# A change to a kernel

A Trainium2 kernel in raw Bass. Each change is traced through the code before it is run; then its result is given, and at the end why.

## The inputs

From the reference program:

~~~python
D_MODEL = 1024
BATCH = 1
SEQ = 512
DEPTH = 2
MEM_LEN = 256
D_FF = 2816
D_CONV = 512
CONV_WIDTH = 31
D_SGU = 512
SGU_GROUPS = 4
SGU_CHUNK = 128
SGU_GROUP_DIM = D_SGU // SGU_GROUPS
NSA_HEADS = 8
NSA_KV_GROUPS = 2
NSA_HEADS_PER_GROUP = NSA_HEADS // NSA_KV_GROUPS
NSA_HEAD_DIM = 64
CMP_LEN = 32
CMP_STRIDE = 16
SEL_BLOCK = 64
TOP_N = 16
WINDOW = 512
Q_BLOCK = 128
X_HEADS = 4
X_HEAD_DIM = 128
N_BRANCHES = 3
NEG_INF = -1e30
FORCE_SCORE = 1e4
EPS = 1e-6
COLS_CONV = 2 * D_CONV
COLS_SGU = 2 * D_SGU
COLS_Q = NSA_HEADS * NSA_HEAD_DIM
COLS_KV = 3 * 2 * NSA_KV_GROUPS * NSA_HEAD_DIM
COLS_NSA_GATE = NSA_HEADS * 3
COLS_MERGE = N_BRANCHES * D_MODEL
IN_COLS = COLS_CONV + COLS_SGU + COLS_Q + COLS_KV + COLS_NSA_GATE + COLS_MERGE
SPLITS = [COLS_CONV,
          COLS_CONV + COLS_SGU,
          COLS_CONV + COLS_SGU + COLS_Q,
          COLS_CONV + COLS_SGU + COLS_Q + COLS_KV,
          COLS_CONV + COLS_SGU + COLS_Q + COLS_KV + COLS_NSA_GATE]
~~~

The reference program's inputs, by name, type and shape:

~~~text
x: float32 [1, 512, 1024]
mem: float32 [1, 256, 1024]
norm_ffn1: float32 [2, 1024]
ffn1_wi: float32 [2, 1024, 5632]
ffn1_wo: float32 [2, 2816, 1024]
norm_mix: float32 [2, 1024]
w_in: float32 [2, 1024, 6424]
conv_w: float32 [2, 31, 512]
conv_b: float32 [2, 512]
conv_ln_g: float32 [2, 512]
conv_ln_b: float32 [2, 512]
conv_out: float32 [2, 512, 1024]
sgu_norm: float32 [2, 512]
sgu_ws: float32 [2, 4, 128, 128]
sgu_b: float32 [2, 4, 128]
sgu_out: float32 [2, 512, 1024]
nsa_q_norm: float32 [2, 64]
nsa_k_norm: float32 [2, 3, 64]
cmp_pe: float32 [2, 2, 32, 64]
cmp_w1: float32 [2, 2, 2048, 64]
cmp_w2: float32 [2, 2, 64, 64]
nsa_out: float32 [2, 512, 1024]
w_out: float32 [2, 1024, 1024]
norm_xattn: float32 [2, 1024]
mem_norm: float32 [2, 1024]
xq: float32 [2, 1024, 512]
xkv: float32 [2, 1024, 1024]
xq_norm: float32 [2, 128]
xk_norm: float32 [2, 128]
xo: float32 [2, 512, 1024]
norm_ffn2: float32 [2, 1024]
ffn2_wi: float32 [2, 1024, 5632]
ffn2_wo: float32 [2, 2816, 1024]
~~~

## The kernel

This version passes the check below. Parts that the changes do not touch are left out, as marked.

~~~python
from contextlib import ExitStack
import concourse.bass as bass
from concourse import mybir
F32 = mybir.dt.float32
F32R = mybir.dt.float32r
BF16 = mybir.dt.bfloat16
ALU = mybir.AluOpType
ACT = mybir.ActivationFunctionType
AX_X = mybir.AxisListType.X
P = 128
EPS = 1e-6
NEG = -1e30
def trunk(nc, x, mem, norm_ffn1, ffn1_wi, ffn1_wo, norm_mix, w_in, conv_w, conv_b, conv_ln_g,
# ... lines 14 to 16 left out
    _, T, D = x.shape
    L = norm_ffn1.shape[0]
    M = mem.shape[1]
    F = ffn1_wo.shape[1]
    CONV_W, DC = conv_w.shape[1:]
    GROUPS, CHUNK = sgu_b.shape[1:]
    DS = sgu_norm.shape[1]
    DH = nsa_q_norm.shape[1]
# ... lines 25 to 32 left out
    KD = D // P
    KB = DC // P
    TT = T // P
    FT = F // P
# ... lines 37 to 40 left out
    PAIRS = HEADS // KVG
    NG = 3 * HEADS
    slope = [2.0 ** (-8.0 * (h + 1) / HEADS) for h in range(HEADS)]
    CH = [8, 8, FT - 16]
    FFN = 2 * FT + 3 * KD
    U_MIX = FFN
    U_CONV = U_MIX
    U_KV = U_CONV + 8
# ... lines 49 to 51 left out
    U_NG = U_Q1 + 1
    U_QP2 = U_NG + 2
# ... lines 54 to 57 left out
    U_XO = U_XQ + 4
    U_F2 = U_XO + 4
    U = U_F2 + FFN
    assert U % 4 == 0
    ctx = ExitStack()
    with ctx:
        def sb(name, shape, dt=F32):
            return ctx.enter_context(nc.sbuf_tensor(name, shape, dt))
# ... lines 66 to 68 left out
        xT = sb("xT", [P, KD, T])
# ... lines 70 to 75 left out
        qT = sb("qT", [P, 4, T])
# ... lines 77 to 83 left out
        tmp3 = sb("tmp3", [P, 3, T])
# ... lines 85 to 100 left out
        bdon = sb("bdon", [P, P])
# ... lines 102 to 115 left out
        g8 = sb("g8", [P, PAIRS + 1])
        islope = sb("islope", [P, PAIRS])
# ... lines 118 to 124 stand in the diff
        cacc = convb[:, 4 * TP:4 * TP + 4 * T].rearrange("p (j t) -> p j t", j=4)
        HL = CMP_LEN // 2
# ... lines 127 to 133 left out
        xnat = big[:, :].rearrange("p (a d) -> p a d", a=TT)
        sil, sr, hb = tmp3[:, 0, :], tmp3[:, 1, :], tmp3[:, 2, :]
# ... lines 136 to 149 left out
        ctab = convb[:, 0:4 * P].rearrange("p (a c) -> p a c", a=4)
        G_F1, G_MIX, G_X, G_MEM, G_F2 = 0, 8, 16, 24, 32
# ... lines 152 to 155 left out
        pg = ctx.enter_context(nc.psum_tensor("pg", [P, 4, T], F32))
        pA = ctx.enter_context(nc.psum_tensor("pA", [P, 4, T], F32))
        pS, pT, pO = pA[:, 0:2, :], pA[:, 2, :], pA[:, 3, :]
# ... lines 159 to 169 left out
            c = COLS[s % TT]
            return [(b, k) for b in range(2) for k in range(c + 1)] + [(2, 0)]
# ... lines 172 to 179 stand in the diff
                order.append((i - 1, g))
                seq.append((i - 1, g))
            if i in EXTRA:
                order.append(EXTRA[i])
# ... lines 184 to 216 left out
        def sig(name, per_layer, lead=0):
            rises[name] = (per_layer, lead)
            return ctx.enter_context(nc.semaphore(name))
        def risen(s, layer, n):
            per_layer, lead = rises[s.name]
            return layer * per_layer + (lead + n)
# ... lines 223 to 226 left out
        evac = sig("evac", U, 8)
# ... lines 228 to 233 left out
        stat_rt = sig("stat_rt", 11)
# ... lines 235 to 241 stand in the diff
        cmp_act = sig("cmp_act", 1)
# ... lines 243 to 248 left out
        ng_in = sig("ng_in", 1)
        ng_sig = sig("ng_sig", 1)
# ... lines 251 to 257 left out
        sg_cp = sig("sg_cp", TT)
        sg_mm = sig("sg_mm", TT)
# ... lines 260 to 300 left out
        xo_l = sig("xo_l", 4)
# ... lines 302 to 319 stand in the diff
        pconst = ctx.enter_context(nc.semaphore("pconst"))
        block = ctx.enter_context(nc.Block())
# ... lines 322 to 325 left out
        def _(sp):
            for a in range(TT):
                sp.dma_start(xnat[:, a, :], x[0, a * P:(a + 1) * P, :]).then_inc(pro_ld, 16)
            def k_rows(w):
                return w.rearrange("(k p) c -> p k c", p=P)
            def unit(l, u, i, src, kt=KD):
                s = u % 2
                sp.wait_ge(split_l, risen(split_l, l, u - 1 + 4 * i))
                half = kt // 2
                for h in (1, 0):
                    sp.dma_start(raw[:, s, h * half:(h + 1) * half, :], src(h, half))\
                        .then_inc(landed[s], 16)
# ... lines 338 to 341 left out
            def at_col(w, c0, width=P):
                def src(h, half):
                    return k_rows(w)[:, h * half:(h + 1) * half, bass.ds(c0, width)]
                return src
# ... lines 346 to 351 stand in the diff
                for half in range(2):
                    r = slice(half * DH, (half + 1) * DH)
                    for i in range(2):
                        rows = cmp_w1[l][i].rearrange("(j d) e -> d j e", d=DH)
                        for x in range(2):
                            load_small(w1[i][x][r, :, :], rows[:, x * HL:(x + 1) * HL, :])
                        load_small(w2[r, i, :], cmp_w2[l][i])
            def ffn(l, u, wi, wo, before_last=None):
                ft = 0
                for ch, n in enumerate(CH):
                    if before_last and ch == len(CH) - 1:
                        before_last(l)
                    with sp.Fori(0, n // 2) as i:
                        for c in range(4):
                            a, b = divmod(c, 2)
                            c0 = i * (2 * P) + (b * F + (ft + a) * P)
                            unit(l, u + c, i, at_col(wi, c0))
                    u += 2 * n
                    rows_ = wo[ft * P:(ft + n) * P, :]
                    with sp.Fori(0, KD // 4) as i:
                        for c in range(4):
                            unit(l, u + c, i, at_col(rows_, i * (4 * P) + c * P), n)
                    u += KD
                    ft += n
            with sp.Fori(0, L) as l:
# ... lines 377 to 388 left out
                def pair_loads(u, j):
                    sp.wait_ge(split_l, risen(split_l, l, u - 1))
# ... lines 391 to 399 left out
                for i in range(2):
                    u = U_NG + i
                    sp.wait_ge(split_l, risen(split_l, l, u - 1))
# ... lines 403 to 414 left out
                for n in range(24):
# ... lines 416 to 418 left out
                    else:
                        sp.wait_ge(split_l, risen(split_l, l, u - 1))
# ... lines 421 to 427 left out
                    if n == 18:
                        sp.wait_ge(st_mm, risen(st_mm, l, NSTEP))
                        sp.dma_start(memn, mem[0].rearrange("(a p) d -> p a d", p=P))\
                            .then_inc(memld, 16)
                for u0, w, n in ((U_XKV, xkv[l], 8), (U_WO, w_out[l], 8), (U_XQ, xq[l], 4)):
                    with sp.Fori(0, n // 4) as i:
                        for c in range(4):
                            unit(l, u0 + c, i, at_col(w, i * (4 * P) + c * P))
# ... lines 436 to 439 left out
                for c in range(4):
                    unit(l, U_XO + c, 0, two_tiles(xo[l], 2 * c))
# ... lines 442 to 451 stand in the diff
            pool.sem_inc(split_l, risen(split_l, 0, 0))
            pool.memset(ident[:, :], 0.0)
            pool.memset(ones[:, :], 1.0)
            pool.memset(bdon[:, :], 0.0)
# ... lines 456 to 521 left out
        def _(pe):
            mm = pe.matmul
            def unit(l, u, i, kt, rh, rl, n=T, before=None, between=None):
                s = u % 4
                pe.wait_ge(split_l, risen(split_l, l, u + 1 + 4 * i))
                pe.wait_ge(evac, risen(evac, l, u - 3 + 4 * i))
                o = pg[:, s, 0:n]
                for k in range(kt):
                    if before:
                        before(k)
                    mm(o, wH[:, s, k, :], rh(k), start=(k == 0), stop=False)
                    if between:
                        between()
                    mm(o, wH[:, s, k, :], rl(k), start=False, stop=False)
                    if between:
                        between()
                    last = mm(o, wL[:, s, k, :], rh(k), start=False, stop=(k == kt - 1))
                    if k == kt - 1:
                        last.then_inc(unit_mm, 1)
                    if between:
                        between()
            def stat(l, s, weights, n=T):
                pe.wait_ge(stat_in, risen(stat_in, l, s + 1 if s < 6 else s))
                mm(pO[:, 0:n], weights[:, :], sacc[:, 0:n], start=True, stop=True)\
                    .then_inc(stat_mm, 1)
            def within(n, piece):
                done = [0]
                def between():
                    done[0] += 1
                    if done[0] == n:
                        piece()
                return between
            gH, gL = (lambda k: gxH[:, k, :]), (lambda k: gxL[:, k, :])
# ... lines 555 to 558 left out
            def ffn(l, u, f, n_norm, s_norm):
                ft = 0
                for ch, n in enumerate(CH):
                    first = 0
                    if ch == 0:
                        for c in range(4):
                            unit(l, u + c, 0, KD, gH, gL,
                                 before=norm_ready(l, n_norm) if c == 0 else None,
                                 between=within(14, lambda: stat(l, s_norm, ones))
                                 if c == 1 and s_norm else None)
                            if c == 1 and s_norm == 0:
                                stat(l, s_norm, ones)
                        first = 1
                    with pe.Fori(first, n // 2) as i:
                        for c in range(4):
                            unit(l, u + c, i, KD, gH, gL)
                    u += 2 * n
                    def hid(k):
                        pe.wait_ge(hid_l, risen(hid_l, l, f * FT + ft + k + 1))
# ... lines 578 to 583 stand in the diff
                return pe.transpose(dst, src, ident[0:k, 0:k])
# ... lines 585 to 587 left out
            for k in range(KD):
                if k >= 4:
                    pe.wait_ge(pro_cp, k - 4 + 1)
# ... lines 591 to 606 stand in the diff
                    pe.wait_ge(t_free, risen(t_free, l, n + 1))
                    pe.wait_ge(evac, risen(evac, l, U_KV + 4 + 2 * n))
# ... lines 609 to 618 stand in the diff
                for j in range(3, 8):
# ... lines 620 to 627 stand in the diff
                def cmp_ready(k):
# ... lines 629 to 632 left out
                unit(l, U_Q0, 0, KD, gH, gL, before=cmp_ready)
                for i in range(2):
                    for j in range(CMP_LEN):
                        for g in range(KVG):
                            r = slice(g * DH, (g + 1) * DH)
                            last = mm(pA[r, 2 + g, 32 * i:32 * i + NCMP],
# ... lines 639 to 659 left out
                for j in range(1, 8):
                    unit(l, U_SGU + j, 0, KD, gH, gL)
                    if j == 1:
                        stat(l, 4, bdon, NCMP)
                        v_rows(1)
                    if j == 2:
                        stat(l, 5, bdon)
                    if 3 <= j < 7:
                        v_squares(j - 3)
                unit(l, U_Q1, 0, KD, gH, gL)
                for i in range(2):
                    unit(l, U_NG + i, 0, 4, lambda k: gxH[:, 4 * i + k, :],
# ... lines 672 to 678 stand in the diff
                    last.then_inc(ng_tr, 1)
                def v_turned(c):
# ... lines 681 to 687 stand in the diff
                    for g in range(GROUPS):
                        last = turn(pT[:, g * P:(g + 1) * P], vG[:, g, c * P:(c + 1) * P])
                    last.then_inc(sg_tr, 1)
                def mixed(c):
                    pe.wait_ge(sg_cp, risen(sg_cp, l, c + 1))
                    if c == 0:
                        pe.wait_ge(stat_rt, risen(stat_rt, l, 8))
                    if c:
                        pe.wait_ge(sg_out, risen(sg_out, l, c))
                    for g in range(GROUPS):
                        last = mm(pO[:, g * P:(g + 1) * P], sq[:, c % 2, g * P:(g + 1) * P],
                                  wsT[:, g, :], start=True, stop=True)
                    last.then_inc(sg_mm, 1)
                def scores(key):
# ... lines 702 to 704 left out
                    if isinstance(key, str):
                        j = int(key[1:])
                        pe.wait_ge(q_ok, risen(q_ok, l, j + 1))
# ... lines 708 to 722 left out
                def t_bank(key):
# ... lines 724 to 726 left out
                    else:
                        pe.wait_ge(sg_cp, risen(sg_cp, l, TT))
# ... lines 729 to 776 left out
                def branch(n, between=None):
# ... lines 778 to 783 left out
                    unit(l, branch_unit_of(n), 0, KB, lambda k: hH[:, BR[br] + k, :],
                         lambda k: hL[:, BR[br] + k, :], before=ready if n % 8 == 0 else None,
                         between=between)
                def opening(p):
                    if p in (0, 3, 6, 10):
                        v_turned((0, 3, 6, 10).index(p))
                    if p in (5, 9, 12, 15):
# ... lines 791 to 797 stand in the diff
                    if p == 13:
                        scores((0, 1))
                def attention(i, p):
# ... lines 801 to 803 left out
                    elif i in EXTRA and p == 3 * EXTRA_AT[i]:
                        middle(EXTRA[i], {"q2": 8, "mean": 9, "var": 10, "q3": 11}[EXTRA[i]])
                    elif p in (1, 8):
                        if i < NS:
                            scores((i, p // 8))
                    elif p == 16:
# ... lines 810 to 813 left out
                def every(step, piece):
                    done = [0]
                    def between():
# ... lines 817 to 820 left out
                between = every(4, opening)
# ... lines 822 to 825 left out
                for i in range(1, NS + 1):
                    between = every(2, lambda p: attention(i, p))
# ... lines 828 to 845 left out
                def xv_turned(i):
                    pe.wait_ge(evac, risen(evac, l, U_XKV + 6 + 2 * i))
# ... lines 848 to 888 left out
                def x_scores(h):
# ... lines 890 to 893 left out
                    pe.wait_ge(evac, risen(evac, l, U_XQ + h + 1))
# ... lines 895 to 925 left out
                for j in range(4):
                    unit(l, U_XQ + j, 0, KD, lambda k: xnorm_tile(hH, gxH, k),
                         lambda k: xnorm_tile(hL, gxL, k),
                         before=norm_ready(l, 2) if j == 0 else None,
                         between=every(3, lambda p: beside_queries(j, p)))
                def xo_tile(m, ks):
                    s, at = (U_XO + m // 2) % 4, m % 2 * 4
                    o = pg[:, (U_XO + m) % 4, :]
                    if ks[0] == 0:
                        pe.wait_ge(split_l, risen(split_l, l, U_XO + m // 2 + 1))
                        if m < 4:
                            pe.wait_ge(evac, risen(evac, l, U_XO + m - 3))
# ... lines 938 to 962 left out
                    xo_tile(m, range(4))
# ... lines 964 to 977 stand in the diff
            def copy(o, i, **kw):
                return act.activation(o, i, ACT.Copy, **kw)
            def split(l, u, i=0):
                s, n = u % 2, rows_of(u)
                act.wait_ge(landed[s], risen(landed[s], l, 32 * (u // 2 + 1) + 64 * i))
                if u in (U_F2, U_F2 + 1):
                    act.wait_ge(xo_mm, risen(xo_mm, l, 2 * (u - U_F2) + 2))
                elif u == U_F2 + 2:
# ... lines 986 to 988 left out
                copy(wH[:, u % 4, 0:n, :], raw[:, s, 0:n, :]).then_inc(split_h, 1)
            def ahead(l, u, i=0):
                if u + 3 < U + 2:
                    assert made[0] == u + 3
                    made[0] += 1
# ... lines 994 to 1000 stand in the diff
                    elif u0 == U_XO:
                        act.wait_ge(evac, risen(evac, l, u0 + k - 3))
                    elif u0 is None:
                        act.wait_ge(pro_cp, k + 1)
                    else:
                        act.wait_ge(evac, risen(evac, l, u0 + k + 1))
                    copy(dst(k), xT[:, k, :], scale=col(gain + k)).then_inc(gx_h, 1)
                def square(k):
                    act.wait_ge(sq_used, risen(sq_used, l, KD * n + k - 1))
                    act.activation(sq[:, k % 2, :], xT[:, k, :], ACT.Square).then_inc(sq_done, 1)
                if u0 is None:
                    for k in range(KD):
                        high(k)
                for k in range(KD):
                    if u0 is not None:
                        if u0 == U_XO:
# ... lines 1017 to 1024 stand in the diff
                    for k in range(KD):
                        square(k)
            def root(l, s, dst, scale, n=T):
# ... lines 1028 to 1052 stand in the diff
                          (conv_ln_g, P_LG), (conv_ln_b, P_LB), (sgu_norm, P_SG),
                          (xq_norm, P_XQ), (xk_norm, P_XK)):
                n = g.shape[1] // P
                act.dma_start(ctab[at:at + n, 0:L, :], g.rearrange("l (a b) -> a l b", b=P))\
                  .then_inc(pro_par, 16)
            for half in range(2):
                cols = slice(half * DH, (half + 1) * DH)
                for g, at in ((nsa_q_norm.rearrange("l (a c) -> a l c", a=1), P_NQ),
                              (nsa_k_norm.rearrange("l a c -> a l c"), P_NK),
                              (cmp_pe.rearrange("l i a c -> i a l c")[0], P_PE),
# ... lines 1063 to 1072 stand in the diff
            act.wait_ge(par_in, 1)
            norm(0, 0, G_F1, gx_tile, None)
            with act.Fori(0, L) as l:
# ... lines 1076 to 1078 left out
                ffn(l, 0, (1, G_MIX, gx_tile))
                def conv_gate(j):
                    act.wait_ge(evac, risen(evac, l, U_CONV + 2 * j + 2))
                    act.activation(sil, tb[:, 1, :], ACT.Sigmoid).then_inc(conv_sig, 1)
                ahead(l, U_CONV)
                ahead(l, U_CONV + 1)
# ... lines 1085 to 1103 left out
                for j in range(8):
# ... lines 1105 to 1111 left out
                    act.wait_ge(evac, risen(evac, l, U_SGU + j + 1))
                    dst = vG[:, j, :] if j < 4 else uG[:, j - 4, :]
                    act.activation(dst, tb[:, j % 2, :], ACT.Gelu_apprx_tanh).then_inc(gelu, 1)
# ... lines 1115 to 1124 left out
                def v_out(c):
                    act.wait_ge(sg_tr, risen(sg_tr, l, c + 1))
                    if c >= 2:
                        act.wait_ge(sg_mm, risen(sg_mm, l, c - 1))
                    copy(sq[:, c % 2, :], pT).then_inc(sg_cp, 1)
                def merge_gate(n):
                    t = tb[:, n % 2, :]
                    act.wait_ge(evac, risen(evac, l, gate_unit(n) + 1))
# ... lines 1133 to 1156 left out
                def turned_out(s, g):
# ... lines 1158 to 1163 left out
                    copy(pt[0:rows, n % RING, 0:m], pT[0:rows, 0:m]).then_inc(st_out, 1)
                def pair_high(j):
                    if j == 0:
                        copy(hH[:, BR["C"], :], qT[:, 0, :]).then_inc(c_h, 1)
                        return
                    act.wait_ge(pv, risen(pv, l, GRP[last_group(TT * j + TT - 1)] + 1))
                    copy(hH[:, BR["C"] + j, :], pO).then_inc(c_h, 1)
# ... lines 1171 to 1180 stand in the diff
                v_out(3)
                ahead(l, gate_unit(0))
                exps(0, 0)
                ahead(l, gate_unit(1))
                exps(0, 1)
                act.wait_ge(sg_out, risen(sg_out, l, TT))
                for k in range(KB):
                    copy(hH[:, BR["B"] + k, :], uG[:, k, :]).then_inc(br_h, 1)
                weighted(0)
                merge_gate(0)
                for i in range(1, NS + 1):
                    n = len(groups(i - 1))
                    if i == 5:
                        act.wait_ge(pv, risen(pv, l, GRP[last_group(3)] + 1))
                        copy(qT[:, 0, :], pO).then_inc(o_st, 1)
# ... lines 1196 to 1216 left out
                    ahead(l, gate_unit(i + 1))
# ... lines 1218 to 1224 left out
                        turned_out(i - 1, g)
# ... lines 1226 to 1232 stand in the diff
                        for k in range(KB):
# ... lines 1234 to 1239 left out
                def merged_high(m):
# ... lines 1241 to 1243 left out
                    copy(merged_tile(hH, gxH, m), mrg[:, m, :]).then_inc(m_h, 1)
# ... lines 1245 to 1282 left out
                def x_square(h):
                    act.wait_ge(evac, risen(evac, l, U_XQ + h + 1))
                    if h >= 2:
                        act.wait_ge(xst_mm, risen(xst_mm, l, XSTEP["z", h - 2] + 1))
                    act.activation(sq[:, h % 2, :], qT[:, h, :], ACT.Square).then_inc(x_sq, 1)
# ... lines 1288 to 1299 left out
                def x_turned_out(h, a):
# ... lines 1301 to 1303 left out
                    copy(xpt[:, a, :], pT).then_inc(xst_out, 1)
                def x_high(h):
                    act.wait_ge(xpv, risen(xpv, l, h + 1))
                    copy(hH[:, h, :], pO).then_inc(xo_h, 1)
# ... lines 1308 to 1324 left out
                ahead(l, U_XO)
# ... lines 1326 to 1335 left out
                x_high(3)
# ... lines 1337 to 1350 stand in the diff
            def ready(l, u, i=0):
                dve.wait_ge(unit_mm, risen(unit_mm, l, u + 1 + 4 * i))
                return pg[:, u % 4, :]
            def scaled(dst, l, u, by=None):
                bank = ready(l, u)
                return TTt(dst, bank, rstd[:, :] if by is None else by, ALU.mult).then_inc(evac, 1)
            def stat_given(s):
                dve.drain().then_inc(stat_in, 1)
            def root_of(l, s, dst, n=T):
                dve.wait_ge(stat_rt, risen(stat_rt, l, mm_index(s) + 1))
                dve.reciprocal(dst[:, 0:n], dst[:, 0:n])
                dve.drain()
            def norm(l, n, dH, dL, gain, update, late=False):
# ... lines 1364 to 1395 left out
            def residual(l, u, by):
                def update(k):
                    bank = ready(l, u + k)
                    STT(xT[:, k, :], bank, by, xT[:, k, :], ALU.mult, ALU.add).then_inc(evac, 1)
                return update
            def ffn(l, u, f, last_norm):
                ft = 0
                for ch, n in enumerate(CH):
                    with dve.Fori(0, n // 2) as i:
                        for c in range(2):
                            hid = f * FT + ft + c + 1 + 2 * i
                            bank = ready(l, u + 2 * c, i)
                            TTt(tb[:, 0, :], bank, rstd[:, :], ALU.mult).then_inc(evac, 1)
                            dve.wait_ge(silu, risen(silu, l, hid))
                            TTt(sr, sil, rstd[:, :], ALU.mult)
                            dve.drain()
                            bank = ready(l, u + 2 * c + 1, i)
                            TTt(hb, bank, sr, ALU.mult).then_inc(evac, 1)
                            dve.wait_ge(hid_h, risen(hid_h, l, hid))
                            slot = bass.ds(i * 2 + c, 1)
                            flat = "p a t -> p (a t)"
                            TTt(hL[:, slot, :].rearrange(flat), hb,
                                hH[:, slot, :].rearrange(flat).bitcast(F32),
                                ALU.subtract).then_inc(hid_l, 1)
                    u += 2 * n
                    if ch == len(CH) - 1 and last_norm:
                        norm(l, *last_norm, residual(l, u, 0.5))
                    else:
                        for m in range(KD):
                            residual(l, u, 0.5)(m)
                    u += KD
                    ft += n
# ... lines 1428 to 1431 left out
            dve.memset(pall[:, L, :], 0.0)
# ... lines 1433 to 1440 stand in the diff
            def gains():
                TS(g8[:, 0:PAIRS], islope[:, :], col(P_NQ), None, ALU.mult)
# ... lines 1443 to 1464 stand in the diff
                    TTt(sacc[:, 0:n], src, src, ALU.mult)
                    stat_given(None)
                def normed(l, s, x_, g, n=T):
                    root_of(l, s, rv, n)
                    return STT(x_, x_, g, rv[:, 0:n], ALU.mult, ALU.mult)
                taps = [0] * KB
                inputs = []
                banks, held = [pA[:, 1, :], pA[:, 0, :]], {}
                def conv(count, last_held=False):
                    while count and any(taps[j] < CONV_W for j in inputs):
                        for j in [j for j in inputs if taps[j] < CONV_W][:2]:
                            k = taps[j]
                            if not count:
                                continue
                            o = held.get(j, cacc[:, j, :])
                            if k == 0 and banks:
                                held[j] = banks.pop()
                            if j in held and (k == CONV_W - 1 or last_held):
                                banks.append(held.pop(j))
                            to = held.get(j, cacc[:, j, :])
                            w = col(P_CW + j * CONV_W + k)
                            if k == 0:
                                TS(to, cin[:, j, 0:T], w, col(P_CB + j), ALU.mult, ALU.add)
                            else:
                                STT(to, cin[:, j, k:k + T], w, o, ALU.mult, ALU.add)
                            taps[j] += 1
                            count -= 1
                        dve.drain()
                    if last_held:
                        assert not held
                        banks.clear()
# ... lines 1496 to 1560 left out
                for j in range(2, 8):
# ... lines 1562 to 1572 left out
                    else:
                        conv(5)
                scaled(qT[:, 1, :], l, U_Q1)
                squares(qT[:, 1, :])
                conv(4)
                conv(len(held), True)
                dve.drain().then_inc(q_ok, 1)
                scaled(hb, l, U_NG)
                scaled(sr, l, U_NG + 1)
                dve.drain()
                TTt(sr, sr, hb, ALU.add).then_inc(ng_in, 1)
                def mixed(c):
                    dve.wait_ge(sg_mm, risen(sg_mm, l, c + 1))
                    t = (hb, sr)[c % 2]
                    TTt(t, pO, bbc[:, :, :].rearrange("p g t -> p (g t)"), ALU.add)
                    dve.drain()
                    uc = uG[:, :, c * P:(c + 1) * P]
                    TTt(uc, uc, t.rearrange("p (g t) -> p g t", g=4), ALU.mult)\
                        .then_inc(sg_out, 1)
# ... lines 1592 to 1655 left out
                def branch(n):
# ... lines 1657 to 1660 left out
                    STT(t, tb[:, n % 2, :], 1.0, bank, ALU.add, ALU.mult).then_inc(evac, 1)
# ... lines 1662 to 1673 left out
                def pair_low(j):
                    dve.wait_ge(c_h, risen(c_h, l, j + 1))
# ... lines 1676 to 1689 stand in the diff
                mixed(2)
                maxes(0, 1)
                mixed(3)
                dve.drain()
                weigh(0)
                low("B", 0)
# ... lines 1696 to 1703 stand in the diff
                        last = TS(sil, pT, -1.0 / DC, None, ALU.mult)
                    else:
                        last = TS(rv[:, :], pT, 1.0 / (DC if key == "var" else DH), EPS, ALU.mult,
                                  ALU.add)
                    last.then_inc(st_out, 1)
                def late_pair(j):
# ... lines 1710 to 1712 left out
                    STT(qT[:, j, :], qT[:, j, :], g8[:, j:j + 1], rv[:, :], ALU.mult, ALU.mult)
                    dve.drain().then_inc(q_ok, 1)
                def centred(k):
                    TTt(cacc[:, k, :], cacc[:, k, :], sil, ALU.add)
# ... lines 1717 to 1722 left out
                for i in range(1, NS + 1):
# ... lines 1724 to 1754 left out
                        centred(3)
# ... lines 1756 to 1762 stand in the diff
                        if i % TT == 0:
                            weigh_c(i // TT)
                        if i % TT == TT - 1 and i // TT + 1 < PAIRS:
                            maxes_c(i // TT + 1)
                    if i in (4, 6):
                        middle_out(EXTRA[i])
                    if i == 8:
                        low("A", 4, (2, 3))
                    if i == 1:
# ... lines 1772 to 1778 stand in the diff
                        conv(KB * CONV_W)
# ... lines 1780 to 1823 left out
                for h in range(8):
                    bank = ready(l, U_XKV + h)
                    dst = kx[:, h, :] if h < 4 else tb[:, (h - 4) // 2,
                                                       ((h - 4) % 2) * M:((h - 4) % 2 + 1) * M]
                    dve.tensor_copy(dst, bank[:, 0:M]).then_inc(evac, 1)
# ... lines 1829 to 1844 left out
                dve.tensor_copy(vx[:, :, 2:4, :],
                                pT.rearrange("p (a h c) -> p a h c", a=2, h=2)).then_inc(xv_cp, 1)
                norm(l, 2, lambda k: xnorm_tile(hH, gxH, k), lambda k: xnorm_tile(hL, gxL, k), G_X,
                     residual(l, U_WO, 0.5))
                def x_query(h):
                    bank = ready(l, U_XQ + h)
                    dve.tensor_copy(qT[:, h, :], bank).then_inc(evac, 1)
# ... lines 1852 to 1902 left out
                def xo_update(k):
# ... lines 1904 to 1907 left out
                    TTt(xT[:, k, :], pg[:, (U_XO + k) % 4, :], xT[:, k, :], ALU.add)\
                        .then_inc(xo_ev if k < 4 else evac, 1)
                norm(l, 3, gx_high, gx_low, G_F2, xo_update, True)
                root_of(l, 15, rstd)
# ... lines 1912 to 1923 stand in the diff
        'mem_norm', 'xq', 'xkv', 'xq_norm', 'xk_norm', 'xo', 'norm_ffn2', 'ffn2_wi', 'ffn2_wo']
# ... lines 1925 to 1941 left out
~~~

## The check

Each version is built for the chip and then run in the instruction-level simulator with its race detector on. The run must end, and the outputs must be finite and agree with the reference within bounds. A version can fail by a data race, a semaphore race, a deadlock, NaN or inf, wrong values, a read of memory that it has not written, or a refusal by the build. The simulator fills memory that was never written with NaN and refuses most reads of bytes that still belong to an earlier tile.

## Change 1, to the kernel above

~~~diff
--- before.py
+++ after.py
@@ -118,7 +118,8 @@
         mst = sb("mst", [P, 2])
         NP_ROWS = 126
         NPAR = NP_ROWS + 4 * CONV_W
-        pall = sb("pall", [P, L + 1, NPAR])
+        pall = sb("pall", [P, L + 1, NP_ROWS])
+        cwt = sb("cwt", [P, P])
         par = sb("par", [P, NPAR])
         TP = T + CONV_W - 1
         cin = convb[:, 0:4 * TP].rearrange("p (j t) -> p j t", j=4)
@@ -172,8 +173,8 @@
         def groups(s):
             n = len(entries(s))
             return [entries(s)[i:i + 2] for i in range(0, n, 2)]
-        EXTRA = {2: "q2", 4: "mean", 6: "var", 10: "q3"}
-        EXTRA_AT = {2: 3, 4: 4, 6: 5, 10: 3}
+        EXTRA = {3: "q2", 4: "mean", 6: "var", 10: "q3"}
+        EXTRA_AT = {3: 3, 4: 4, 6: 5, 10: 3}
         order, seq = [], []
         for i in range(1, NS + 1):
             for g in range(len(groups(i - 1))):
@@ -235,7 +236,7 @@
         silu = sig("silu", 2 * FT)
         hid_h = sig("hid_h", 2 * FT)
         hid_l = sig("hid_l", 2 * FT)
-        small = sig("small", 16 * 14)
+        small = sig("small", 16 * 18)
         memld = sig("memld", 16 * 1)
         blk_in = sig("blk_in", 1)
         cmp1 = sig("cmp1", 1)
@@ -302,18 +303,20 @@
         xo_mm = sig("xo_mm", 4)
         xo_ev = sig("xo_ev", 4)
         par_in = sig("par_in", 1)
+        cw_tr = sig("cw_tr", 1)
         q_ok = sig("q_ok", PAIRS)
         xk_ok = sig("xk_ok", 2)
         consts = ctx.enter_context(nc.semaphore("consts"))
         pro_ld = ctx.enter_context(nc.semaphore("pro_ld"))
         pro_par = ctx.enter_context(nc.semaphore("pro_par"))
-        pro_cw = ctx.enter_context(nc.semaphore("pro_cw"))
         pro_tr = ctx.enter_context(nc.semaphore("pro_tr"))
         pro_cp = ctx.enter_context(nc.semaphore("pro_cp"))
         fin_tr = ctx.enter_context(nc.semaphore("fin_tr"))
+        fin0_tr = sig("fin0_tr", 1)
+        fin0_cp = sig("fin0_cp", 1)
         fin_act = ctx.enter_context(nc.semaphore("fin_act"))
         fin_dve = ctx.enter_context(nc.semaphore("fin_dve"))
-        FIN = (fin_act, fin_act, fin_act, fin_dve, fin_act, fin_dve, fin_act, fin_dve)
+        FIN = (fin_act, fin_act, fin_dve, fin_act)
         def fin_count(n):
             return FIN[:n + 1].count(FIN[n])
         stored = ctx.enter_context(nc.semaphore("stored"))
@@ -346,6 +349,9 @@
             def small_loads(l):
                 def load_small(dst, src):
                     sp.dma_start(dst, src).then_inc(small, 16)
+                for j in range(4):
+                    load_small(cwt[j * CONV_W:(j + 1) * CONV_W, :],
+                               conv_w[l, :, j * P:(j + 1) * P])
                 load_small(wsn[:, :, :], sgu_ws[l].rearrange("g t s -> t g s"))
                 load_small(bbc[:, :, :].rearrange("p g t -> p (g t)"),
                            sgu_b[l].rearrange("g t -> (g t)").partition_broadcast(P))
@@ -442,10 +448,14 @@
                 ffn(l, U_F2, wi2, wo2)
             for u in range(2):
                 unit(L, u, 0, cols_of(ffn1_wi[0], u * P))
-            for n in range(2 * TT):
-                a, cols = n // 2, slice(n % 2 * T, (n % 2 + 1) * T)
-                sp.wait_ge(FIN[n], fin_count(n))
-                sp.dma_start(out[0, a * P:(a + 1) * P, cols], xnat[:, a, cols]).then_inc(stored, 16)
+            sp.wait_ge(fin0_cp, risen(fin0_cp, L, 0))
+            for hf in range(2):
+                for a in range(TT):
+                    cols = slice(hf * T, (hf + 1) * T)
+                    if hf:
+                        sp.wait_ge(FIN[a], fin_count(a))
+                    sp.dma_start(out[0, a * P:(a + 1) * P, cols], xnat[:, a, cols])\
+                      .then_inc(stored, 16)
             sp.wait_ge(stored, 16 * 2 * TT)
         @block.gpsimd
         def _(pool):
@@ -578,6 +588,13 @@
                     for m in range(KD):
                         unit(l, u + m, 0, n, lambda k: hH[:, k, :], lambda k: hL[:, k, :],
                              before=hid if m == 0 else None)
+                        if f == 1 and ch == len(CH) - 1 and m == 5:
+                            pe.wait_ge(evac, risen(evac, l, u + 4))
+                            for a in range(TT):
+                                for k in range(4):
+                                    last = turn(pA[:, a, k * P:(k + 1) * P],
+                                                xT[:, k, a * P:(a + 1) * P])
+                            last.then_inc(fin0_tr, 1)
                     u += KD
                     ft += n
             def turn(dst, src, k=P):
@@ -591,16 +608,11 @@
                 for a in range(TT):
                     last = turn(pg[:, k % 4, a * P:(a + 1) * P], xnat[:, a, k * P:(k + 1) * P])
                 last.then_inc(pro_tr, 1)
-                if k == 5:
+                if k == 4:
                     pe.wait_ge(pro_par, 16 * (11 + 8))
                     for l in range(L):
                         last = turn(pT[:, l * P:l * P + NP_ROWS], ctab[0:NP_ROWS, l, :], NP_ROWS)
                     last.then_inc(pro_tr, 1)
-            pe.wait_ge(pro_cw, 16 * 4)
-            for l in range(L):
-                last = turn(pA[:, 0, l * P:l * P + 4 * CONV_W],
-                            ctab[0:4 * CONV_W, L + l, :], 4 * CONV_W)
-            last.then_inc(pro_tr, 1)
             with pe.Fori(0, L) as l:
                 ffn(l, 0, 0, 0, 0)
                 def v_rows(n):
@@ -609,10 +621,11 @@
                     for a in range(TT):
                         last = turn(pT[:, a * P:(a + 1) * P], tb[:, n, a * P:(a + 1) * P])
                     last.then_inc(v_tr, 1)
+                pe.wait_ge(small, risen(small, l, 16 * 18))
+                turn(pA[:, 0, 0:4 * CONV_W], cwt[0:4 * CONV_W, :], 4 * CONV_W).then_inc(cw_tr, 1)
                 unit(l, U_CONV, 0, KD, gH, gL, before=norm_ready(l, 1))
                 unit(l, U_CONV + 1, 0, KD, gH, gL)
                 unit(l, U_CONV + 2, 0, KD, gH, gL, between=within(6, lambda: stat(l, 1, ones)))
-                pe.wait_ge(small, risen(small, l, 224))
                 for g in range(GROUPS):
                     last = turn(pT[:, g * P:(g + 1) * P], wsn[:, g, :])
                 last.then_inc(ws_tr, 1)
@@ -620,8 +633,7 @@
                     unit(l, U_CONV + j, 0, KD, gH, gL)
                 for j in range(4):
                     unit(l, U_KV + j, 0, KD, gH, gL)
-                stat(l, 2, bdon)
-                unit(l, U_KV + 4, 0, KD, gH, gL)
+                unit(l, U_KV + 4, 0, KD, gH, gL, between=within(6, lambda: stat(l, 2, bdon)))
                 v_rows(0)
                 unit(l, U_KV + 5, 0, KD, gH, gL)
                 stat(l, 3, bdon)
@@ -672,7 +684,7 @@
                          lambda k: gxL[:, 4 * i + k, :])
                 stat(l, 7, bdon)
                 def gates_turned():
-                    pe.wait_ge(sg_cp, risen(sg_cp, l, 2))
+                    pe.wait_ge(sg_cp, risen(sg_cp, l, 3))
                     pe.wait_ge(ng_sig, risen(ng_sig, l, 1))
                     for a in range(TT):
                         last = turn(pT[:, a * P:(a + 1) * P], hb[:, a * P:(a + 1) * P])
@@ -681,7 +693,7 @@
                     if c == 0:
                         pe.wait_ge(vn, risen(vn, l, 1))
                         pe.wait_ge(t_free, risen(t_free, l, 3))
-                    elif c == 2:
+                    elif c == 3:
                         pe.wait_ge(t_free, risen(t_free, l, 4))
                     else:
                         pe.wait_ge(sg_cp, risen(sg_cp, l, c))
@@ -791,7 +803,7 @@
                         mixed((5, 9, 12, 15).index(p))
                     if p == 2:
                         scores("c0")
-                    if p == 4:
+                    if p == 7:
                         gates_turned()
                     if p == 8:
                         scores((0, 0))
@@ -964,14 +976,9 @@
                 ffn(l, U_F2, 1, 3, 15)
             pe.wait_ge(evac, risen(evac, L, 0))
             for a in range(TT):
-                for hf in range(2):
-                    n = 2 * a + hf
-                    if n >= 4:
-                        pe.wait_ge(FIN[n - 4], fin_count(n - 4))
-                    for k in range(4):
-                        last = turn(pg[:, n % 4, k * P:(k + 1) * P],
-                                    xT[:, 4 * hf + k, a * P:(a + 1) * P])
-                    last.then_inc(fin_tr, 1)
+                for k in range(4):
+                    last = turn(pg[:, a, k * P:(k + 1) * P], xT[:, 4 + k, a * P:(a + 1) * P])
+                last.then_inc(fin_tr, 1)
         @block.scalar
         def _(act):
             made = [0]
@@ -994,7 +1001,7 @@
                     split(l, u + 3, i)
             def gx_tile(k):
                 return gxH[:, k, :]
-            def norm(l, n, gain, dst, u0, late=False):
+            def norm(l, n, gain, dst, u0, late=False, lead=0):
                 def high(k):
                     if u0 == U_XO and k < 4:
                         act.wait_ge(xo_ev, risen(xo_ev, l, k + 1))
@@ -1017,8 +1024,13 @@
                             if k == 6:
                                 ahead(l, U_XO + 3)
                         else:
-                            ahead(l, u0 + k)
+                            ahead(l, u0 + k + lead)
                         high(k)
+                        if n == 4 and k == 6:
+                            act.wait_ge(fin0_tr, risen(fin0_tr, l, 1))
+                            for a in range(TT):
+                                last = copy(xnat[:, a, 0:T], pA[:, a, :])
+                            last.then_inc(fin0_cp, 1)
                     if not late:
                         square(k)
                 if late:
@@ -1028,25 +1040,25 @@
                 act.wait_ge(stat_mm, risen(stat_mm, l, mm_index(s) + 1))
                 act.activation(dst[:, 0:n], pO[:, 0:n], ACT.Sqrt, bias=eps[:, 0:1],
                                scale=scale).then_inc(stat_rt, 1)
-            def ffn(l, u, last_norm):
+            def ffn(l, u, last_norm, lead=0):
                 for ch, n in enumerate(CH):
                     start = made[0]
                     with act.Fori(0, n // 2) as i:
                         for c in range(2):
-                            ahead(l, u + 2 * c, i)
+                            ahead(l, u + 2 * c + lead, i)
                             act.wait_ge(evac, risen(evac, l, u + 2 * c + 1 + 4 * i))
                             act.activation(sil, tb[:, 0, :], ACT.Silu).then_inc(silu, 1)
-                            ahead(l, u + 2 * c + 1, i)
+                            ahead(l, u + 2 * c + 1 + lead, i)
                             act.wait_ge(evac, risen(evac, l, u + 2 * c + 2 + 4 * i))
                             copy(hH[:, bass.ds(i * 2 + c, 1), :].rearrange("p a t -> p (a t)"),
                                  hb).then_inc(hid_h, 1)
                     made[0] = start + 2 * n
                     u += 2 * n
                     if ch == len(CH) - 1 and last_norm:
-                        norm(l, *last_norm, u)
+                        norm(l, *last_norm, u, lead=lead)
                     else:
                         for m in range(KD):
-                            ahead(l, u + m)
+                            ahead(l, u + m + lead)
                     u += KD
             for g, at in ((norm_ffn1, G_F1), (norm_mix, G_MIX), (norm_xattn, G_X),
                           (mem_norm, G_MEM), (norm_ffn2, G_F2), (conv_b, P_CB),
@@ -1063,10 +1075,6 @@
                               (cmp_pe.rearrange("l i a c -> i a l c")[1], P_PE + CMP_LEN)):
                     n = g.shape[0]
                     act.dma_start(ctab[at:at + n, 0:L, cols], g).then_inc(pro_par, 16)
-            for j in range(4):
-                act.dma_start(ctab[j * CONV_W:(j + 1) * CONV_W, L:2 * L, :],
-                              conv_w[:, :, j * P:(j + 1) * P].rearrange("l k c -> k l c"))\
-                   .then_inc(pro_cw, 16)
             act.wait_ge(consts, 1)
             split(0, 0)
             split(0, 1)
@@ -1171,10 +1179,10 @@
                 def conv_high(k):
                     copy(hH[:, BR["A"] + k, :], cacc[:, k, :]).then_inc(br_h, 1)
                 v_out(0)
+                ahead(l, U_QP2)
+                v_out(1)
                 act.wait_ge(ng_in, risen(ng_in, l, 1))
                 act.activation(hb, sr, ACT.Tanh, scale=0.5).then_inc(ng_sig, 1)
-                ahead(l, U_QP2)
-                v_out(1)
                 ahead(l, U_QP2 + 1)
                 v_out(2)
                 exps_c(0)
@@ -1226,7 +1234,7 @@
                     if i < NS:
                         weighted(i)
                     merge_gate(i)
-                    if i in (2, 6, 10):
+                    if i in (3, 6, 10):
                         act.wait_ge(st_out, risen(st_out, l, STEP[EXTRA[i]] + 1))
                         act.activation(rv[:, :], rv[:, :], ACT.Sqrt).then_inc(mid_rt, 1)
                     if i == 7:
@@ -1337,14 +1345,14 @@
                 ahead(l, U_XO + 1)
                 ahead(l, U_XO + 2)
                 norm(l, 3, G_F2, gx_tile, U_XO, True)
+                ahead(l, U_F2)
                 root(l, 15, rstd, 1.0 / D)
                 act.wait_ge(par_in, risen(par_in, l, 2))
-                ffn(l, U_F2, (4, G_F1, gx_tile))
-            for n in range(2 * TT):
-                if FIN[n] is fin_act:
-                    a, hf = divmod(n, 2)
-                    act.wait_ge(fin_tr, n + 1)
-                    copy(xnat[:, a, hf * T:(hf + 1) * T], pg[:, n % 4, :]).then_inc(fin_act, 1)
+                ffn(l, U_F2, (4, G_F1, gx_tile), 1)
+            for a in range(TT):
+                if FIN[a] is fin_act:
+                    act.wait_ge(fin_tr, a + 1)
+                    copy(xnat[:, a, T:2 * T], pg[:, a, :]).then_inc(fin_act, 1)
         @block.vector
         def _(dve):
             TTt, TS, STT = dve.tensor_tensor, dve.tensor_scalar, dve.scalar_tensor_tensor
@@ -1433,8 +1441,8 @@
             dve.sem_inc(sq_used, risen(sq_used, 0, 0))
             dve.wait_ge(consts, 1)
             for k in range(KD):
-                dve.wait_ge(pro_tr, k + 1 if k < 6 else k + 2)
-                if k == 6:
+                dve.wait_ge(pro_tr, k + 1 if k < 5 else k + 2)
+                if k == 5:
                     dve.tensor_copy(par[:, 0:NP_ROWS], pT[:, 0:NP_ROWS]).then_inc(par_in, 1)
                 dve.tensor_copy(xT[:, k, :], pg[:, k % 4, :]).then_inc(pro_cp, 1)
             dve.drain().then_inc(evac, risen(evac, 0, 0))
@@ -1443,22 +1451,20 @@
                 TS(g8[:, PAIRS:PAIRS + 1], col(P_XQ), col(P_XK), float(XDH) ** -0.5, ALU.mult,
                    ALU.mult)
             def par_of(n):
-                dve.tensor_copy(par[:, :], pall[:, bass.ds(n, 1), :]
+                dve.tensor_copy(par[:, 0:NP_ROWS], pall[:, bass.ds(n, 1), :]
                                 .rearrange("p a c -> p (a c)")).then_inc(par_in, 1)
                 dve.drain()
                 gains()
             norm(0, 0, gx_high, gx_low, G_F1, None)
-            dve.wait_ge(pro_tr, KD + 2)
-            dve.tensor_copy(par[:, NP_ROWS:NPAR], pA[:, 0, 0:4 * CONV_W])
             for l in range(1, L):
-                dve.tensor_copy(pall[:, l, 0:NP_ROWS], pT[:, l * P:l * P + NP_ROWS])
-                dve.tensor_copy(pall[:, l, NP_ROWS:NPAR],
-                                pA[:, 0, l * P:l * P + 4 * CONV_W])
+                dve.tensor_copy(pall[:, l, :], pT[:, l * P:l * P + NP_ROWS])
             gains()
             dve.drain()
             with dve.Fori(0, L) as l:
                 root_of(l, 0, rstd)
                 ffn(l, 0, 0, (1, gx_high, gx_low, G_MIX))
+                dve.wait_ge(cw_tr, risen(cw_tr, l, 1))
+                dve.tensor_copy(par[:, NP_ROWS:NPAR], pA[:, 0, 0:4 * CONV_W])
                 root_of(l, 1, rstd)
                 def squares(src, n=T):
                     dve.drain()
@@ -1676,14 +1682,14 @@
                     TTt(hL[:, BR["C"] + j, :], qT[:, 0, :] if j == 0 else pO,
                         hH[:, BR["C"] + j, :].bitcast(F32), ALU.subtract).then_inc(c_l, 1)
                 maxes_c(0)
+                mixed(0)
+                scaled(qT[:, 2, :], l, U_QP2)
                 dve.wait_ge(ng_tr, risen(ng_tr, l, 1))
                 TS(gates[:, :, :], pT[:, :].rearrange("p (a c) -> p a c", a=4)[:, :, 0:NG], 0.5,
                    0.5, ALU.mult, ALU.add)
                 dve.drain()
                 cmp0 = gates[:, 0, 0:NG:3]
                 TS(cmp0, cmp0, valid[:, 0:1], None, ALU.mult).then_inc(t_free, 1)
-                mixed(0)
-                scaled(qT[:, 2, :], l, U_QP2)
                 maxes(0, 0)
                 mixed(1)
                 scaled(qT[:, 3, :], l, U_QP2 + 1)
@@ -1696,8 +1702,6 @@
                 dve.wait_ge(gelu, risen(gelu, l, 8))
                 gate(0)
                 weigh_c(0)
-                normed(l, 7, qT[:, 1, :], g8[:, 1:2])
-                dve.drain().then_inc(q_ok, 1)
                 def middle_out(key):
                     dve.wait_ge(st_mm, risen(st_mm, l, STEP[key] + 1))
                     if key == "mean":
@@ -1756,7 +1760,9 @@
                     if i == 6:
                         squared(3)
                         stat_given(None)
-                    if i in (2, 10):
+                    if 1 <= i <= 3:
+                        conv(2)
+                    if i in (3, 10):
                         middle_out(EXTRA[i])
                     if i < NS:
                         weigh(i)
@@ -1772,7 +1778,8 @@
                         squares(qT[:, 2, :])
                         conv(4)
                     if i == 2:
-                        conv(4)
+                        normed(l, 7, qT[:, 1, :], g8[:, 1:2])
+                        dve.drain().then_inc(q_ok, 1)
                     if i == 4:
                         late_pair(2)
                     if i == 3:
@@ -1912,12 +1919,10 @@
                 par_of(l + 1)
                 ffn(l, U_F2, 1, (4, gx_high, gx_low, G_F1))
                 dve.drain()
-            for n in range(2 * TT):
-                if FIN[n] is fin_dve:
-                    a, hf = divmod(n, 2)
-                    dve.wait_ge(fin_tr, n + 1)
-                    dve.tensor_copy(xnat[:, a, hf * T:(hf + 1) * T], pg[:, n % 4, :])\
-                       .then_inc(fin_dve, 1)
+            for a in range(TT):
+                if FIN[a] is fin_dve:
+                    dve.wait_ge(fin_tr, a + 1)
+                    dve.tensor_copy(xnat[:, a, T:2 * T], pg[:, a, :]).then_inc(fin_dve, 1)
 _INS = ['x', 'mem', 'norm_ffn1', 'ffn1_wi', 'ffn1_wo', 'norm_mix', 'w_in', 'conv_w', 'conv_b',
         'conv_ln_g', 'conv_ln_b', 'conv_out', 'sgu_norm', 'sgu_ws', 'sgu_b', 'sgu_out',
         'nsa_q_norm', 'nsa_k_norm', 'cmp_pe', 'cmp_w1', 'cmp_w2', 'nsa_out', 'w_out', 'norm_xattn',
~~~

### Trace

**Step 1. The hunks in order.**
- `pall` shrinks to `NP_ROWS` columns; new `cwt` [P, P].
- `EXTRA`: "q2" moves from i = 2 to i = 3, with `EXTRA_AT` 3.
- `small` goes from 14 to 18 loads per layer; new `cw_tr`, `fin0_tr`, `fin0_cp`; `pro_cw` is removed; `FIN` has 4 entries.
- SP: four `cwt` loads per layer; output stored half by half.
- PE ffn: at f = 1, last chunk, m = 5, transposes of `xT` 0..3 into all four `pA` banks.
- PE prologue: parameter transpose moves from k = 5 to k = 4; the conv weight transpose moves into the layer (`pA[:, 0]`).
- PE: the `small` wait moves up; `stat(l, 2)` moves inside unit U_KV+4.
- PE: `gates_turned` moves from p = 4 to p = 7, after `v_turned(2)`; its waits and those of `v_turned` change.
- PE tail: only the upper half is transposed.
- ACT: `lead` in `norm` and `ffn`; `pA` copied to `xnat` at k = 6; tanh placed after `v_out(1)`; the "q2" sqrt at i = 3.
- DVE: prologue counts; `par` conv columns from `pA[:, 0]`; `mixed(0)` and `scaled(qT[:, 2, :])` before the `ng_tr` wait; `normed(l, 7)` at i = 2; extra `conv(2)`; the tail.

**Step 2. Conv weights.** Four loads fill `cwt` rows 0..123, since 4 * 31 = 124. The transpose reads exactly `cwt[0:124, :]` after `small` reaches 288 * (l + 1) = 16 * 18 per layer. Column j*31+k of the result is tap k of block j, as `col(P_CW + j * CONV_W + k)` expects. DVE copies it to `par[:, 126:250]` after `cw_tr`, and `root_of(l, 1, rstd)` drains before any tap reads it. DVE's own `held` banks write `pA[:, 0]` only after this copy. Where `small_loads` is called is left out, as are any other waits on `small`.

**Step 3. Prologue counts.** `pro_tr` becomes 5 after tile k = 4, 6 after the parameters, and 7 after k = 5. DVE at k = 5 waits for 7 and then reads `pT`, so the parameters have landed. At k = 7 it waits for 9, which also covers the later `pall` reads. `pall[:, l, :]` is 126 columns wide and the source is 126 wide, so the shapes agree.

**Step 4. The early half of the output.** Can the `pA` transposes meet an old reader? PE waits `evac` at u + 4, so `xT` 0..3 are updated, and DVE reached those updates only through `root_of(l, 15, rstd)`, whose `stat_rt` wait follows ACT's read of `pO`. ACT waits for `fin0_tr` and copies four banks, and its squares 6 and 7 follow in its strict FIFO. The next `stat` into `pO` waits for `stat_in`, downstream of those squares by the norm's sum, although that DVE body is partly left out. Is there a cycle? ACT's `high(6)` needs unit u + 6, which PE issues after the transposes, and these need only evac u + 4. No cycle appears. What else shares `big` at that time is left out.

**Step 5. `lead`.** After `ahead(l, U_XO + 3)`, `made[0]` is U_F2 + 3. The new `ahead(l, U_F2)` makes it U_F2 + 4, and the loop's first call, `ahead(l, u + 0 + 1, i)`, expects u + 4. The later ones expect u+5, u+6 and u+7. At the down projection with u = U − 8, m = 0..5 split U−4..U+1, and m = 6 is stopped by `u + 3 < U + 2`. Splitting v + 4 needs slot v % 4, freed by unit v, which is finished before the evac that ACT waits on next. The counts agree.

**Step 6. `pT` order in the opening.** PE now issues v0 (p = 0), v1 (p = 3, `sg_cp` 1), v2 (p = 6, `sg_cp` 2), gates (p = 7, `sg_cp` 3), v3 (p = 10, `t_free` 4). ACT's `v_out(2)` supplies `sg_cp` 3 and does not depend on the gates. DVE raises `t_free` after reading the gates out of `pT`. The bank itself is handed over correctly.

**Step 7. `hb` in the opening.** The gates travel through `hb`. ACT writes it:
`act.activation(hb, sr, ACT.Tanh, scale=0.5).then_inc(ng_sig, 1)`, and PE reads it in `gates_turned`: `turn(pT[:, a * P:(a + 1) * P], hb[:, a * P:(a + 1) * P])`.
Who else writes `hb` now? DVE's `mixed(c)` has `t = (hb, sr)[c % 2]` and then `TTt(t, pO, bbc..., ALU.add)`. For c = 0, t is `hb`, all 512 columns.

Before the change, DVE ran `dve.wait_ge(ng_tr, risen(ng_tr, l, 1))` and then `mixed(0)`, so the overwrite followed PE's read. Now `mixed(0)` stands above that wait. Its only wait is `sg_mm` 1.

**Step 8. Does `sg_mm` 1 order anything with the tanh or the transpose?** PE raises it in its own `mixed(0)` at p = 5. Waits there are `sg_cp` 1, from `v_out(0)`, and `stat_rt` 8. In ACT's order the tanh comes after `v_out(0)`, `ahead(l, U_QP2)` and `v_out(1)`, so `sg_cp` 1 does not cover it. PE's read of `hb` is at p = 7, after p = 5 in its queue, so `sg_mm` 1 cannot cover that read either. In the reverse direction, `ng_sig` and `sg_cp` 3 come from ACT, and neither waits on DVE's `mixed(0)`: the tanh needs only `ng_in`, raised earlier by DVE. `sg_out` 1 from DVE gates only PE's `mixed(1)` at p = 9, after the gates. DVE's write of `hb` is therefore unordered with ACT's write and with PE's read.

The engines are independent processors unless a semaphore joins them, as the Trainium skill's architecture overview ("The Big Picture") says. If DVE's write lands after the tanh, the gates become the SGU sum. If the tanh lands first after it, `uG` may be multiplied by tanh values. Every layer executes this.

**Step 9. `sr`.** `mixed(1)` writes `sr`, which the tanh reads. Its `sg_mm` 2 follows p = 9 in PE, after `gates_turned` waited for `ng_sig`. That one is ordered.

**Step 10. The later moves.** `normed(l, 7)` at i = 2 reads `rv` before `middle_out("q2")` rewrites it at i = 3, and the latter also precedes the i = 3 work. `conv(2)` drains after each pass and only advances `taps`. Whether p = 9 at i = 3 is free depends on `COLS`, left out, and where "c1" is scored is left out too.

**Step 11. Tail.** PE waits for all evacs, writes four distinct `pg` banks, and `FIN` counts 1, 2, 1, 3 match the copies. SP waits for `fin0_cp` = L for the first half.

**Step 12. Weighing.** The one fault proved by printed lines is on `hb`: DVE's `mixed(0)` now writes it with no wait on `ng_tr`, against ACT's tanh write and PE's transpose read. The missing order exists on every schedule, and the first layer reaches it. Wrong gates would be a consequence, but the detector should meet the race first. The forecast is a data race.

Verdict before the run: it fails with a data race (chance of passing: 4 in 100).

### Result

The version failed with a data race.

~~~text
RaceCondition: Single-core race (core 0)
WRITE(tmp3) without proper synchronization with prior op WRITE(tmp3) which is Activation instruction #222, but this WRITE is only synchronized with Activation instructions through #219.
Prior Instruction I-10142 : ACT Activation wait:S[ng_in]>=R[Activation_tmp_10004] out=[dt.float32@tmp3_set+1024:[[1536, 128], [1, 512]]] in=[dt.float32@tmp3_set+512:[[1536, 128], [1, 512]], 0, 0.5, 0] func=ActivationFunctionType.Tanh  update:S[ng_sig]++1
Current Instruction I-12937 : DVE TensorTensor wait:S[sg_mm]>=R[DVE_tmp_12603] out=[dt.float32@tmp3_set+1024:[[1536, 128], [1, 512]]] in=[dt.float32@pA_set+1536:[[2048, 128], [1, 512]], dt.float32@bbc_set:[[512, 128], [1, 512]]] op=AluOpType.add 
~~~

## Trying a fix

Steps 7 and 8 found this. Activation I-10142 is the tanh into `hb`; DVE I-12937 is `mixed(0)`'s add of `pO` and `bbc`, both at `tmp3_set+1024`. `sg_mm` 1 carries Activation only through #219, not #222. `mixed(0)` must follow `ng_tr`, covering PE's read too.

~~~diff
--- before.py
+++ after.py
@@ -1683,5 +1683,4 @@
                         hH[:, BR["C"] + j, :].bitcast(F32), ALU.subtract).then_inc(c_l, 1)
                 maxes_c(0)
-                mixed(0)
                 scaled(qT[:, 2, :], l, U_QP2)
                 dve.wait_ge(ng_tr, risen(ng_tr, l, 1))
@@ -1691,4 +1690,5 @@
                 cmp0 = gates[:, 0, 0:NG:3]
                 TS(cmp0, cmp0, valid[:, 0:1], None, ALU.mult).then_inc(t_free, 1)
+                mixed(0)
                 maxes(0, 0)
                 mixed(1)
~~~

PE transposes the gates at p = 7 after `ng_sig`, so `ng_tr` puts both the tanh and the transpose before `mixed(0)`. PE needs `sg_out` 1 only at p = 9 and `t_free` 4 at p = 10, so no cycle appears. Counts and space stay. The first race may have hidden another: the later `q_ok` 2, the longer life of `rv` and the moved "q2" step rest partly on left-out lines. A pass is somewhat likelier than not. Chance of passing: 66 in 100.

The patched version deadlocked.

~~~text
DeadlockException: Deadlock detected!
simulate(): machine quiescent with 7 timeline(s) still parked — deadlock:
  Core 0: ACT waits for PE, PE waits for ACT.
  The program has branches, so an instruction said to be still to come may never run.
  Core 0: ACT is stuck at I-10361 (RegisterAlu, just before kernel.py:986): st_mm (Sem152) is 10 and must be >= 11. PE I-5164 (Matmult, kernel.py:601) adds 1 on each pass of its loop, and PE is stuck in that loop at I-5436; 59 more instructions would add to it.
  Core 0: PE is stuck at I-5436 (RegisterAlu, just before kernel.py:785): st_out (Sem153) is 10 and must be >= 11. ACT I-10215 (Activation, kernel.py:986) adds 1 on each pass of its loop, and ACT is stuck in that loop at I-10361; 59 more instructions would add to it.
[cut]
~~~

### A second try, on top of the first

The race is gone; the first cause held, and a deadlock it hid now shows. ACT wants `st_mm` 11 for the copy of step 10, while PE wants `st_out` 11 before a matmul at line 785; both counts are 10. PE thus runs ahead of step 10. `order` puts "q2" after every group of i = 3, but `EXTRA_AT` fixes it at p = 9, the value that served i = 2. Likely, since `COLS` and the group positions are left out, i = 3 has four groups: steps 7, 8, 9 stand at p = 0, 3, 6, and "q2", step 11, meets p = 9 before group step 10. Nothing can then raise either count. The extra must follow all groups; 5 gives p = 15, as "var" already uses, before p = 16.

~~~diff
--- before.py
+++ after.py
@@ -175,5 +175,5 @@
             return [entries(s)[i:i + 2] for i in range(0, n, 2)]
         EXTRA = {3: "q2", 4: "mean", 6: "var", 10: "q3"}
-        EXTRA_AT = {3: 3, 4: 4, 6: 5, 10: 3}
+        EXTRA_AT = {3: 5, 4: 4, 6: 5, 10: 3}
         order, seq = [], []
         for i in range(1, NS + 1):
~~~

At p = 15 the groups of i = 3 have likely all been transposed, so PE's order agrees with `order` and the two counts climb together. `STEP` and the totals stay. The risk is that DVE's `middle_out` at i = 3 now waits for a later piece of PE, which could close a cycle through left-out lines, or that `rv` or "c1" hides another fault behind the late `q_ok` 2. A pass is somewhat likelier than not. Chance of passing: 62 in 100.

The patched version passed the check.

The pass confirms that the two patches together are enough in the simulator; the patched version was not run on a chip. The first adds the missing order between engines; the second gives "q2" a later position in PE's own order. The first gives up the early `mixed(0)`; a separate temporary for even c would be another place to mend. The four groups at i = 3 and their positions were guessed, because the lines that fix them are left out. "q2" is issued from an `elif` whose earlier branches are partly left out, so the printed lines do not settle whether at p = 9 it was issued too early or passed over. No run shows that 5, rather than 4, was needed, nor tests the second edit alone.

## Why change 1 failed

Two engines' accesses to the same bytes, at least one of them a write, need an order between them, given by a semaphore wait or a chain of such waits. The rule comes from the message and the code. Before the change, the `ng_tr` wait above `mixed(0)` protected `hb`: it followed both ACT's tanh and PE's read.

The second fault has its own rule: PE must issue the steps in the sequence that `order` numbers, because the waits on `st_mm` and `st_out` count steps. Moving "q2" to i = 3 put its number after all groups of that round, but kept the position that had served i = 2. Both runs after the race agree with this: the deadlock at the old position, and the pass at the later one.

A chip could be harmed by the race too. The Trainium skill's "The Big Picture" says engines run in parallel unless a semaphore joins them, so DVE's sum could replace the gates before PE transposes them, or the tanh could overwrite the sum before it multiplies `uG` (not run).

The trace in hindsight. Steps 7 and 8 decided the race and hold. PE's read of `hb` is a second unordered access in the same fault, which the message does not report; in the patched version the `ng_tr` wait orders both before `mixed(0)`. Recounting 288, 126 to 250, the `pro_tr` values 7 and 9, the `lead` counts and the `FIN` counts 1, 2, 1, 3 gives the same numbers. Step 10 asked whether p = 9 at i = 3 is free: the deadlock, and the pass with only that position changed, show that it did not serve, so the race that step 12 proved was not the version's only fault. Steps 2 and 4 left doubts on unprinted lines, other `small` waits and users of `big`; the patched version's pass reported no fault there.

To carry over. When a call is moved above a semaphore wait, expand its temporaries for that call's index and check each against the other engines' writes and reads that the wait had covered. When a numbered step moves to another round, check that its issue position still follows every step numbered before it.
